# A change to a kernel

A Trainium2 kernel in raw Bass. Each change is traced through the code before it is run; then its result is given, and at the end why.

## The inputs

From the reference program:

~~~python
D_MODEL = 1024
BATCH = 1
SEQ = 256
DEPTH = 1
HEAD_DIM = 64
DIFF_WIDTH = D_MODEL // 2
DIFF_V_DIM = 2 * HEAD_DIM
N_DIFF_HEADS = DIFF_WIDTH // DIFF_V_DIM
MOBA_WIDTH = D_MODEL - DIFF_WIDTH
N_MOBA_HEADS = MOBA_WIDTH // HEAD_DIM
MIX_WIDTH = DIFF_WIDTH + MOBA_WIDTH
DQ_COLS = N_DIFF_HEADS * 2 * HEAD_DIM
DK_COLS = N_DIFF_HEADS * 2 * HEAD_DIM
DV_COLS = N_DIFF_HEADS * DIFF_V_DIM
MQ_COLS = N_MOBA_HEADS * HEAD_DIM
MK_COLS = N_MOBA_HEADS * HEAD_DIM
MV_COLS = N_MOBA_HEADS * HEAD_DIM
IN_WIDTH = DQ_COLS + DK_COLS + DV_COLS + MQ_COLS + MK_COLS + MV_COLS
Q_BLOCK = 128
MOBA_Q_BLOCK = 64
MOBA_BLOCK = 256
MOBA_TOPK = 3
N_BUCKETS = 32
MAX_DISTANCE = 128
N_BIAS_HEADS = N_DIFF_HEADS + N_MOBA_HEADS
N_GROUPS = 4
EXPERTS_PER_GROUP = 8
N_EXPERTS = N_GROUPS * EXPERTS_PER_GROUP
EXPERT_TOPK = 2
EXPERT_FF = D_MODEL // 2
EPS = 1e-6
NEG = -1e30
kernel_name = "hymba_diff_moba_hmoe_block"
_drawn_inputs = setup_inputs
def setup_inputs(seed: int = 0) -> dict:
    key = jax.random.key(seed)
    ks = jax.random.split(key, 24)
    f32 = jnp.float32
    nrm = lambda k, shape, s: jax.random.normal(k, shape, f32) * s
    gain = lambda k, shape: 1.0 + 0.05 * jax.random.normal(k, shape, f32)
    d = D_MODEL
    return {
        "x": nrm(ks[0], (BATCH, SEQ, d), 1.0),
        "c": nrm(ks[1], (BATCH, d), 1.0),
        "w_ada": nrm(ks[2], (DEPTH, d, 6 * d), 0.5 * d ** -0.5),
        "b_ada": nrm(ks[3], (DEPTH, 6 * d), 0.01),
        "pre_mix_gain": gain(ks[4], (DEPTH, d)),
        "post_mix_gain": gain(ks[5], (DEPTH, d)),
        "pre_ffn_gain": gain(ks[6], (DEPTH, d)),
        "post_ffn_gain": gain(ks[7], (DEPTH, d)),
        "w_in": nrm(ks[8], (DEPTH, d, IN_WIDTH), d ** -0.5),
        "lambda_q1": nrm(ks[9], (DEPTH, HEAD_DIM), 0.1),
        "lambda_k1": nrm(ks[10], (DEPTH, HEAD_DIM), 0.1),
        "lambda_q2": nrm(ks[11], (DEPTH, HEAD_DIM), 0.1),
        "lambda_k2": nrm(ks[12], (DEPTH, HEAD_DIM), 0.1),
        "diff_head_gain": gain(ks[13], (DEPTH, DIFF_V_DIM)),
        "w_out": nrm(ks[14], (DEPTH, MIX_WIDTH, d), MIX_WIDTH ** -0.5),
        "rel_bias": nrm(ks[15], (N_BUCKETS, N_BIAS_HEADS), 0.5),
        "w_group": nrm(ks[16], (DEPTH, d, N_GROUPS), d ** -0.5),
        "b_group": nrm(ks[17], (DEPTH, N_GROUPS), 0.01),
        "w_expert": nrm(ks[18], (DEPTH, d, N_EXPERTS), d ** -0.5),
        "b_expert": nrm(ks[19], (DEPTH, N_EXPERTS), 0.01),
        "w_gate": nrm(ks[20], (DEPTH, N_EXPERTS, d, EXPERT_FF), d ** -0.5),
        "w_up": nrm(ks[21], (DEPTH, N_EXPERTS, d, EXPERT_FF), d ** -0.5),
        "w_down": nrm(ks[22], (DEPTH, N_EXPERTS, EXPERT_FF, d), EXPERT_FF ** -0.5),
    }
def setup_inputs(seed=0):
    import zlib
    import numpy as np
    out = dict(_drawn_inputs(seed))
    spreads = {}
    factors = {'post_ffn_gain': 4.15,
     'lambda_q1': 8.0,
     'lambda_k1': 2.767,
     'b_group': 3.262,
     'b_expert': 2.959}
    for name, (base, spread) in spreads.items():
        noise = np.random.default_rng([zlib.crc32(name.encode()), seed]).standard_normal(out[name].shape)
        drawn = base * np.exp(spread * noise) if base else spread * noise
        out[name] = jnp.asarray(drawn.astype(out[name].dtype))
    for name, factor in factors.items():
        out[name] = (out[name] * factor).astype(out[name].dtype)
    return out
~~~

## The kernel

This version passes the check below. Parts that the changes do not touch are left out, as marked.

~~~python
import math
from contextlib import ExitStack
import concourse.bass as bass
from concourse import mybir
P = 128
SEQ, D = 256, 1024
TT = SEQ // P
DC = D // P
HEAD = 64
N_DIFF, N_MOBA = 4, 8
N_BIAS = N_DIFF + N_MOBA
PAIRS = N_DIFF + N_MOBA // 2
N_BUCKETS, MAX_DISTANCE = 32, 128
N_GROUPS, PER_GROUP = 4, 8
N_EXPERTS = N_GROUPS * PER_GROUP
FF = D // 2
# ... lines 17 to 19 left out
UW = 2048
RING = 12
AHEAD = 2
UPE = 6
SPLITS = 4
SLOTS = 64
PASSES = SEQ // SLOTS
LAST_PAIR = N_EXPERTS // 2 - 1
SPARE = UPE + 3
# ... lines 29 to 39 left out
UNIT_AT = {u: n for n, u in enumerate(UNITS)}
ADA_ORDER = [u for u in UNITS if u[0] == "ada"]
# ... lines 42 to 59 left out
def build(nc, x, c, w_ada, b_ada, pre_mix_gain, post_mix_gain, pre_ffn_gain, post_ffn_gain, w_in,
# ... lines 61 to 65 left out
    with ctx:
        def sb(name, shape, dt=f32, at=ctx):
            return at.enter_context(nc.sbuf_tensor(name, shape, dt))
        def sem(name):
            return ctx.enter_context(nc.semaphore(name))
        W, WL = [], []
        for slot in range(RING):
            with nc.sbuf_tensor(f"W{slot}", [P, UW], f32) as w:
                W.append(w)
            WL.append(sb(f"WL{slot}", [P, UW], f32r))
        X = sb("X", [P, TT, D])
        with nc.sbuf_tensor("Hn", [P, TT, D], f32) as h:
            Hn = h
        HnL = sb("HnL", [P, UW], f32r)
# ... lines 80 to 84 left out
        before = sb("before", [P, P])
        slot_no = sb("slot_no", [P, 2 * SLOTS])
        num32 = sb("num32", [P, TT, N_EXPERTS])
# ... lines 88 to 94 left out
        wr = sb("wr", [P, DC, N_GROUPS + N_EXPERTS])
        brow = sb("brow", [1, N_GROUPS + N_EXPERTS])
        LE = N_EXPERTS + 1
        PG = sb("PG", [P, LE, 4, TT])
        posm = PG[:, :, 0, :].rearrange("p e t -> p t e")
        def gates(part):
            return PG[:, 0:N_EXPERTS, 1 + part, :].rearrange("p e t -> p t e")
        cur = sb("cur", [P, 2, TT])
        cur16 = sb("cur16", [P, 2, 3, TT], bf16)
        gate16 = sb("gate16", [P, TT, N_EXPERTS], bf16)
        maxcnt = sb("maxcnt", [1, 1], i32)
        rt = sb("rt", [P, 10, TT, N_EXPERTS])
        logits = sb("logits", [P, TT, N_GROUPS + N_EXPERTS])
        early = ExitStack()
        toe = sb("toe", [P, N_BIAS, SEQ], at=early)
        S = sb("S", [P, 2, 2, 3 * P], at=early)
        PT = sb("PT", [P, 2, 3 * P], at=early)
        tabT = sb("tabT", [N_BIAS, N_BUCKETS], at=early)
        line = sb("line", [N_BIAS, 3 * P], at=early)
        gain = sb("gain", [P, 3, D], at=early)
        qkT = sb("qkT", [P, 16, SEQ], at=early)
        hT = sb("hT", [P, DC, SEQ], at=early)
        MOD = sb("MOD", [P, 6 * D], at=early)
# ... lines 118 to 123 left out
        WH = sb("WH", [P, SPLITS, UW], f32r)
# ... lines 125 to 130 left out
        YH = sb("YH", [P, D], f32r)
        YL = sb("YL", [P, D], f32r)
        OH = sb("OH", [P, 2, TT, 2 * SLOTS], bf16)
        ST = sb("ST", [P, 2, SEQ], f32r)
        gcol = sb("gcol", [P, 2])
        junk = W[0][:, 0:D]
        PS = ctx.enter_context(nc.psum_tensor("PS", [P, 8, 512], f32))
        OUT = PS[:, 0:4, :].rearrange("p (t n) f -> p t (n f)", t=TT)
        ACC = PS[:, 4:8, :].rearrange("p (t n) f -> p t (n f)", t=TT)
        line_dram = nc.dram_tensor("line_dram", [N_BIAS, 3 * P], f32).ap()
        unit_in = [sem(f"unit_in{s}") for s in range(RING)]
        spare_in = sem("spare_in")
        ada_used, first_used, win_used = sem("ada_used"), sem("first_used"), sem("win_used")
        c_mm, gain_mm, gcol_ready, scale_mm, scale_ready, shift_mm, shift_ready, hT_act, hT_dve = (
            sem(n) for n in ("c_mm", "gain_mm", "gcol_ready", "scale_mm", "scale_ready", "shift_mm", "shift_ready", "hT_act", "hT_dve"))
        xT_mm = sem("xT_mm")
        c_in, x_in, ada_b_in, ada_b_rest, pre_gain_in, gain_in, tab_in, lam_in = (
            sem(n) for n in ("c_in", "x_in", "ada_b_in", "ada_b_rest", "pre_gain_in", "gain_in", "tab_in", "lam_in"))
        router_in, hgain_in, line_out, toe_in = (sem(n) for n in ("router_in", "hgain_in", "line_out", "toe_in"))
        mod_zero, rest_zero, consts, table_set, pool_step = (sem(n) for n in ("mod_zero", "rest_zero", "consts", "table_set", "pool_step"))
        c_silu, mod_mm, mod_row = (sem(n) for n in ("c_silu", "mod_mm", "mod_row"))
        stat_sq, stat_std, stat_inv = sem("stat_sq"), sem("stat_std"), sem("stat_inv")
        h_ready, hT_mm, hT_ready = sem("h_ready"), sem("hT_mm"), sem("hT_ready")
        proj_ready, lam_sum, lam_exp, lam_ready = (sem(n) for n in ("proj_ready", "lam_sum", "lam_exp", "lam_ready"))
        score_mm, score_read, negmax, exp_ready, prob_ready = (sem(n) for n in ("score_mm", "score_read", "negmax", "exp_ready", "prob_ready"))
        pt_mm, pt_ready, pv_mm, y_ready = (sem(n) for n in ("pt_mm", "pt_ready", "pv_mm", "y_ready"))
        sq_mm, rms_ready, inv_rms, diag_ready, rms_mm, ydiff_ready = (
            sem(n) for n in ("sq_mm", "rms_ready", "inv_rms", "diag_ready", "rms_mm", "ydiff_ready"))
# ... lines 159 to 165 stand in the diff
            sem(n) for n in ("gu_read", "gt_mm", "silu_ready", "hid_step", "hid_ready"))
        zero_ready, xh_ready, part_ready, rest_ready, h3_ready = (
            sem(n) for n in ("zero_ready", "xh_ready", "part_ready", "rest_ready", "h3_ready"))
        yh_ready, yl_ready, scat_mm = sem("yh_ready"), sem("yl_ready"), sem("scat_mm")
        gu_half, down_half, yh_half, yl_half = sem("gu_half"), sem("down_half"), sem("yh_half"), sem("yl_half")
        cur_ready, pass_shift, final_row, stored = sem("cur_ready"), sem("pass_shift"), sem("final_row"), sem("stored")
        final_scaled = sem("final_scaled")
        gained, warm = sem("gained"), sem("warm")
        block = ctx.enter_context(nc.Block())
        def projection_bank(b, half):
            return 4 + half if b == 1 else half
        def value_bank(g):
            return 6 + g % 2 if g < N_DIFF else 6
        def output_chunk(g):
            return g if g < N_DIFF else 4 + g
        CHUNKS = 4
        ON_TENSOR = (2, 3)
        def first_done(part, j):
            before_shift = DC - len(ON_TENSOR)
            if part == 1:
                return 2 * (j + 1) - (len(ON_TENSOR) if 2 * j >= ON_TENSOR[0] else 0)
            return before_shift + 2 * (j + 1) + (CHUNKS - 1 if j == DC // 2 - 1 else 0)
        def by_pairs(eng, pair):
            pair(0)
            with eng.Fori(1, LAST_PAIR) as i:
                pair(i)
            pair(LAST_PAIR)
        def most_tokens(eng):
            eng.wait_ge(placed, 1)
            return eng.value_load(maxcnt[0:1, 0:1], min_val=0, max_val=SEQ)
        def more_passes(eng, most, one_pass, p=1):
            with eng.If(most > SLOTS * p):
                one_pass(p)
                if p + 1 < PASSES:
                    more_passes(eng, most, one_pass, p + 1)
        def all_passes(eng, one_pass):
            one_pass(0)
            more_passes(eng, most_tokens(eng), one_pass)
        def experts_before(i, odd, p):
            return i * 2 + (odd + N_EXPERTS * p)
        def units_before(i, odd, p, u):
            return i * (2 * UPE) + (UPE * odd + u + N_EXPERTS * UPE * p)
        def turn_in_pass(i, odd):
            return odd if isinstance(i, int) and i == 0 else 2
        def ahead(i, odd, u, p):
# ... lines 211 to 216 stand in the diff
            return p == 0 and isinstance(i, int) and i == 0 and UPE * odd + u == SPARE
        def unit_arrived(eng, i, odd, u, p):
            if is_spare(i, odd, u, p):
                eng.wait_ge(spare_in, 16)
                return
            fills = uses_of(BASE + UPE * odd + u) + (N_EXPERTS // 2) * p - (UPE * odd + u == SPARE)
            eng.wait_ge(unit_in[ring_slot(odd, u)], i * 16 + 16 * fills)
        def unit_source(e, u):
            if u < 4:
                w = (w_gate, w_up)[u // 2]
                v = w.rearrange("l e (h k p) f -> h (l e) p k f", p=P, h=2)[u % 2]
            else:
                v = w_down.rearrange("l e (h k p) f -> h (l e) p k f", p=P, h=2)[u - 4]
            return v[bass.ds(e, 1)].rearrange("a p k f -> p (a k) f")
        @block.sync
        def _(sp):
            def load(n, source):
                k = source.shape[1]
                sp.dma_start(W[slot_of(n)][:].rearrange("p (k f) -> p k f", k=k), source).then_inc(unit_in[slot_of(n)], 16)
            def wait_reader(n):
                kind, a, b = UNITS[n]
                if kind == "first" and a == 1 and 2 * b in ON_TENSOR:
                    sp.wait_ge(scale_mm, 1)
                elif kind == "first":
                    sp.wait_ge(first_used, first_done(a, b))
                elif kind == "ada":
                    sp.wait_ge(ada_used, ADA_ORDER.index(UNITS[n]) + 1)
                elif kind == "win":
# ... lines 245 to 247 left out
            for n, (kind, a, b) in enumerate(UNITS):
                if n >= RING:
                    wait_reader(n - RING)
                elif n >= AHEAD:
# ... lines 252 to 254 left out
                elif kind == "ada":
                    load(n, w_ada[0, b * P:(b + 1) * P, a * UW:(a + 1) * UW].rearrange("p (k f) -> p k f", k=1))
                elif kind == "win":
# ... lines 258 to 260 left out
            def stream(p):
                first = N_EXPERTS * p * UPE
                for u in range(2 * UPE):
                    if p == 0:
                        wait_reader(BASE + u - RING)
                    else:
                        sp.wait_ge(split_used, first + u + 1 - RING)
                    if p == 0 and u == SPARE:
                        load(BASE + u, unit_source(2 + u // UPE, u % UPE))
                    else:
                        load(BASE + u, unit_source(u // UPE, u % UPE))
                if p == 0:
                    sp.wait_ge(h3_ready, TT)
                    sp.dma_start(Hn[:].rearrange("p t (two f) -> p (t two) f", two=2), unit_source(SPARE // UPE, SPARE % UPE)).then_inc(spare_in, 16)
                    for u in range(2 * UPE):
                        if u != SPARE:
                            sp.wait_ge(split_used, u + 1)
                            load(BASE + u, unit_source(2 + u // UPE, u % UPE))
                with sp.Fori(2 if p == 0 else 1, N_EXPERTS // 2) as i:
                    for u in range(2 * UPE):
                        sp.wait_ge(split_used, i * (2 * UPE) + (first + u + 1 - RING))
                        load(BASE + u, unit_source(i * 2 + u // UPE, u % UPE))
# ... lines 283 to 291 left out
        def _(pool):
# ... lines 293 to 301 left out
            nc.gpsimd.iota(num32[:], pattern=[[0, TT], [1, N_EXPERTS]], base=-64, channel_multiplier=0,
# ... lines 303 to 319 left out
            pool.wait_ge(inv_rms, 1)
            n = N_DIFF * TT
            nc.gpsimd.tensor_tensor(diag, ident[:].rearrange("p (o q) -> p o q", o=1).to_broadcast([P, n, P]),
                                    st[:, 56:56 + n].rearrange("p (n o) -> p n o", o=1).to_broadcast([P, n, P]),
                                    ALU.mult).then_inc(diag_ready, 1)
            pool.wait_ge(gain_in, 48)
            pool.wait_ge(mod_row, 1)
            nc.gpsimd.tensor_tensor(MOD[:, 2 * D:3 * D], MOD[:, 2 * D:3 * D], gain[:, 1, :], ALU.mult).then_inc(gained, 1)
            pool.wait_ge(mod_row, 3)
            nc.gpsimd.tensor_tensor(MOD[:, 4 * D:5 * D], MOD[:, 4 * D:5 * D], gain[:, 2, :], ALU.mult).then_inc(gained, 1)
            pool.wait_ge(mod_row, 4)
            nc.gpsimd.tensor_tensor(G2[:], G2[:], MOD[:, 5 * D:], ALU.mult).then_inc(gained, 1)
            def column(e, buf):
                nc.gpsimd.tensor_copy(cur[:, buf, :], PG[:, bass.ds(e, 1), 0, :].rearrange("p e t -> p (e t)")).then_inc(cur_ready, 1)
            def prepare(e, buf, m, n):
                pool.wait_ge(cur_ready, m)
                if not isinstance(n, int) or n:
                    pool.wait_ge(onehot_ready, n * (TT + 1))
                column(e + 1, 1 - buf)
                for t in range(TT):
                    nc.gpsimd.tensor_scalar(OH[:, buf, t, :], slot_no[:], cur[:, buf, t:t + 1], None,
                                            ALU.is_equal).then_inc(onehot_ready, 1)
                nc.gpsimd.tensor_copy(cur16[:, buf, :, :], PG[:, bass.ds(e, 1), 1:4, :].rearrange("p e a t -> p (e a) t")).then_inc(onehot_ready, 1)
            def one_pass(p):
                at = (N_EXPERTS + 1) * p
                if p == 0:
                    pool.wait_ge(placed, 1)
                else:
# ... lines 348 to 361 stand in the diff
            def broadcast(row, n):
                return bass.AP(row.tensor, row.offset, [[0, P], [1, n]])
            with nc.allow_non_contiguous_dma(reason="small columns"):
                act.dma_start(cR, c.rearrange("b (k p) -> (b k) p", p=P)).then_inc(c_in, 16)
                act.dma_start(gainR, pre_mix_gain.rearrange("b (k p) -> (b k) p", p=P)).then_inc(pre_gain_in, 16)
                act.dma_start(scaleR, b_ada[:, D:2 * D].rearrange("b (k p) -> (b k) p", p=P)).then_inc(ada_b_in, 16)
                act.dma_start(shiftR, b_ada[:, 0:D].rearrange("b (k p) -> (b k) p", p=P)).then_inc(ada_b_in, 16)
                act.dma_start(X[:], x[0].rearrange("(t p) d -> p t d", p=P)).then_inc(x_in, 16)
                act.wait_ge(c_mm, 1)
                nc.scalar.activation(cS[:], PS[:, 0, 0:DC], ACT.Silu).then_inc(c_silu, 1)
                act.dma_start(tabT[:], rel_bias.rearrange("b h -> h b")).then_inc(tab_in, 16)
                act.wait_ge(rest_zero, 1)
                act.dma_start(MOD[0:1, 2 * D:], b_ada[:, 2 * D:]).then_inc(ada_b_rest, 16)
                act.wait_ge(gain_mm, 1)
                nc.scalar.copy(gcols[:], PS[:, 1, 0:DC]).then_inc(gcol_ready, 1)
            def root_mean(n, source, squares):
                nc.scalar.activation(squares, source, ACT.Square, accum_out=st[:, n:n + 1]).then_inc(stat_sq, 1)
                act.wait_ge(stat_sq, n + 1)
                nc.scalar.activation(st[:, n:n + 1], st[:, n:n + 1], ACT.Sqrt, bias=epsb[:], scale=1.0 / D).then_inc(stat_std, 1)
            act.wait_ge(x_in, 16)
            act.wait_ge(consts, 1)
            for t in range(TT):
                root_mean(t, X[:, t, :], Hn[:, t, :])
            for t in range(TT):
                act.wait_ge(stat_inv, t + 1)
                nc.scalar.mul(Hn[:, t, :], X[:, t, :], st[:, 48 + t:49 + t]).then_inc(h_ready, 1)
            act.wait_ge(xT_mm, 2 * TT)
            act.wait_ge(scale_ready, 1)
# ... lines 390 to 458 left out
            for g in range(N_DIFF, PAIRS):
# ... lines 460 to 470 left out
                into = MOD[:, part * D:(part + 1) * D]
                if part == 4:
                    nc.scalar.activation(into, PS[:, 0:2, :].rearrange("p b f -> p (b f)"), ACT.Identity,
                                         bias=ones[:, 0:1]).then_inc(mod_row, 1)
                else:
                    nc.scalar.copy(into, PS[:, 0:2, :].rearrange("p b f -> p (b f)")).then_inc(mod_row, 1)
# ... lines 477 to 480 left out
            for u in range(SPLITS):
                act.wait_ge(unit_in[ring_slot(0, u)], 16 * uses_of(BASE + u))
                nc.scalar.copy(WH[:, u, :], W[ring_slot(0, u)][:]).then_inc(hi_ready, 1)
# ... lines 484 to 507 left out
            def one_pass(p):
                if p:
                    act.wait_ge(scat_mm, N_EXPERTS * p)
                def split_high(i, odd, u):
                    if ahead(i, odd, u, p):
                        return
                    n = units_before(i, odd, p, u)
                    unit_arrived(act, i, odd, u, p)
                    if turn_in_pass(i, odd) or u >= SPLITS or p:
                        act.wait_ge(split_used, n + (1 - SPLITS))
                    source = Hn[:].rearrange("p t f -> p (t f)") if is_spare(i, odd, u, p) else W[ring_slot(odd, u)][:]
                    nc.scalar.copy(WH[:, (UPE * odd + u) % SPLITS, :], source).then_inc(hi_ready, 1)
                def output_high(buf, units):
                    act.wait_ge(split_used, units)
                    nc.scalar.mul(YH[:], PS[:, 2:4, :].rearrange("p b f -> p (b f)"),
                                  gcol[:, buf:buf + 1]).then_inc(yh_ready, 1)
                def tokens(n):
                    act.wait_ge(gather_mm, n + 1)
                    nc.scalar.copy(XT[:, :, 0, :], PS[:, 2, :].rearrange("p (k s) -> p k s", k=DC)).then_inc(xh_ready, 1)
                def gate_up(n):
                    act.wait_ge(split_used, n * UPE + 4)
                    nc.scalar.copy(GU[:], PS[:, 0:2, :].rearrange("p b f -> p (b f)")).then_inc(gu_read, 1)
                def last_half(n, half):
                    act.wait_ge(split_used, n * UPE + 2 * half + 2)
                    nc.scalar.copy(GU[:, half * FF:(half + 1) * FF], PS[:, half, :]).then_inc(gu_read if half else gu_half, 1)
                def last_output(half, units):
                    if half == 0:
                        act.wait_ge(down_half, p + 1)
                    else:
                        act.wait_ge(split_used, units)
                    nc.scalar.mul(YH[:, half * FF:(half + 1) * FF], PS[:, 2 + half, :], gcol[:, 1:2]).then_inc(yh_ready if half else yh_half, 1)
                def silu(n):
                    act.wait_ge(gt_mm, n + 1)
                    nc.scalar.activation(SG[:], PS[:, 0, 0:FC * SLOTS], ACT.Silu).then_inc(silu_ready, 1)
                def slots(n, buf, used):
                    act.wait_ge(prep_mm, n + 1)
                    if used:
                        act.wait_ge(scat_mm, n - 1)
                    nc.scalar.copy(ST[:, buf, :], PS[:, 1, :].bitcast(bf16)[:, 0:SEQ]).then_inc(scatT_ready, 1)
                    nc.scalar.copy(gcol[:, buf:buf + 1], PS[:, 1, SEQ:SEQ + 1]).then_inc(scatT_ready, 1)
                def pair(i):
                    for odd in (0, 1):
                        n = experts_before(i, odd, p)
# ... lines 551 to 560 stand in the diff
                        if turn:
                            output_high(1 - odd, units_before(i, odd, p, 0))
                        for u in (3, 4):
                            split_high(i, odd, u)
                        if is_last(i, odd):
                            last_half(n, 0)
                        split_high(i, odd, 5)
                        if is_last(i, odd):
                            last_half(n, 1)
                by_pairs(act, pair)
                end = N_EXPERTS * (p + 1)
                silu(end - 1)
                nc.scalar.activation(st[:, 14:15], epsb[:], ACT.Sqrt).then_inc(warm, 1)
                last_output(0, UPE * end)
                last_output(1, UPE * end)
                if p:
                    act.wait_ge(scat_mm, end)
            most = most_tokens(act)
            one_pass(0)
            more_passes(act, most, one_pass)
            act.wait_ge(scat_mm, N_EXPERTS)
            root_mean(6, ACC[:, 0, :], junk)
            act.wait_ge(final_scaled, 1)
            root_mean(7, ACC[:, 1, :], junk)
        @block.vector
        def _(dve):
            steps = [0]
            def link(ins):
# ... lines 589 to 591 left out
            def ada(n):
                _, a, k = ADA_ORDER[n]
                at = UNIT_AT[ADA_ORDER[n]]
                dve.wait_ge(unit_in[slot_of(at)], 16 * uses_of(at))
# ... lines 596 to 598 left out
                nc.vector.scalar_tensor_tensor(m, W[slot_of(at)][:, :], cS[:, k:k + 1], m,
                                               ALU.mult, ALU.add).then_inc(ada_used, 1)
            first_ops = [0]
            def first(part, k, begin, end):
                at = UNIT_AT["first", part, k // 2]
                dve.wait_ge(unit_in[slot_of(at)], 16)
# ... lines 605 to 608 left out
                if k == 0:
                    nc.vector.tensor_scalar(m, W[slot_of(at)][:, begin:end], cS[:, k:k + 1], None, ALU.mult).then_inc(first_used, 1)
                    return
                nc.vector.scalar_tensor_tensor(m, W[slot_of(at)][:, (k % 2) * D + begin:(k % 2) * D + end], cS[:, k:k + 1], m,
# ... lines 613 to 645 left out
            link(nc.vector.tensor_tensor(st[:, 12:13], st[:, 11:12], st[:, 10:11], ALU.subtract))
# ... lines 647 to 666 left out
            def probabilities(g):
# ... lines 668 to 674 left out
                for t, cols in ((0, slice(0, P)), (1, slice(P, 3 * P))):
                    for m in range(2):
# ... lines 677 to 683 left out
                        elif m == 1:
# ... lines 685 to 715 left out
            for u in range(SPLITS):
                dve.wait_ge(hi_ready, u + 1)
                nc.vector.tensor_tensor(WL[ring_slot(0, u)][:], W[ring_slot(0, u)][:], WH[:, u, :].bitcast(f32),
                                        ALU.subtract).then_inc(lo_ready, 1)
# ... lines 720 to 735 left out
            for t in range(TT):
                dve.wait_ge(hT_mm, 2 * (t + 1))
                dve.wait_ge(part_ready, t + 1)
                nc.vector.tensor_tensor(Hn[:, t, :], Hn[:, t, :], H3[:, 0, t, :], ALU.subtract).then_inc(rest_ready, 1)
# ... lines 740 to 756 left out
            nc.vector.tensor_tensor(g4(0), G, spread(gm, N_GROUPS), ALU.subtract).then_inc(group_sub, 1)
# ... lines 758 to 764 left out
            o1 = first_of(R[4], m1, 5, N_EXPERTS)
            link(nc.vector.scalar_tensor_tensor(R[7], o1, 3.0 * NEG, R[4], ALU.mult, ALU.add))
            link(nc.vector.tensor_reduce(m2, R[7], AX.X, ALU.max))
            nc.vector.tensor_tensor(d, m2, m1, ALU.subtract).then_inc(pair_sub, 1)
            o2 = first_of(R[7], m2, 8, N_EXPERTS)
# ... lines 770 to 774 left out
            link(nc.vector.tensor_scalar(t1, d, 1.0, None, ALU.add))
            link(nc.vector.reciprocal(t1, t1))
            link(nc.vector.tensor_tensor(t1, t1, gw, ALU.mult))
            link(nc.vector.tensor_tensor(d, d, t1, ALU.mult))
            link(nc.vector.tensor_tensor(R[6], o1, spread(t1, N_EXPERTS), ALU.mult))
            link(nc.vector.tensor_tensor(R[9], o2, spread(d, N_EXPERTS), ALU.mult))
            link(nc.vector.memset(PG[:], -1.0))
            link(nc.vector.memset(PG[:, :, 1:4, :], 0.0))
            link(nc.vector.tensor_tensor(R[3], R[6], R[9], ALU.add))
            for part in range(3):
                if part < 2:
                    link(nc.vector.tensor_copy(gate16[:], R[3]))
                    link(nc.vector.tensor_copy(gates(part), gate16[:]))
                    link(nc.vector.tensor_tensor(R[3], R[3], gates(part), ALU.subtract))
                else:
                    link(nc.vector.tensor_copy(gates(part), R[3]))
            dve.wait_ge(routed, 1)
            dve.wait_ge(pos_mm, 1)
            place = PS[:, 1, 0:TT * N_EXPERTS].rearrange("p (t n) -> p t n", t=TT)
            link(nc.vector.scalar_tensor_tensor(R[1], place, 1.0, R[2], ALU.add, ALU.mult))
            link(nc.vector.tensor_scalar(posm[:, :, 0:N_EXPERTS], R[1], -1.0, None, ALU.add))
            nc.vector.tensor_reduce(maxcnt[:], PS[0:1, 1, 64:64 + N_EXPERTS], AX.X, ALU.max).then_inc(placed, 1)
            for t in range(TT):
                dve.wait_ge(part_ready, TT + t + 1)
                nc.vector.tensor_tensor(H3[:, 2, t, :], Hn[:, t, :], H3[:, 1, t, :], ALU.subtract).then_inc(h3_ready, 1)
            def one_pass(p):
                if p:
                    dve.wait_ge(scat_mm, N_EXPERTS * p)
# ... lines 803 to 809 stand in the diff
                    source, low = W[ring_slot(odd, u)][:], WL[ring_slot(odd, u)][:]
                    if is_spare(i, odd, u, p):
                        source, low = Hn[:].rearrange("p t f -> p (t f)"), HnL[:]
                    nc.vector.tensor_tensor(low, source,
                                            WH[:, (UPE * odd + u) % SPLITS, :].bitcast(f32), ALU.subtract).then_inc(lo_ready, 1)
                def output_low(buf, done):
                    dve.wait_ge(yh_ready, done)
                    nc.vector.scalar_tensor_tensor(YL[:], PS[:, 2:4, :].rearrange("p b f -> p (b f)"), gcol[:, buf:buf + 1],
                                                   YH[:].bitcast(f32), ALU.mult, ALU.subtract).then_inc(yl_ready, 1)
                def last_output(half, done):
                    cols = slice(half * FF, (half + 1) * FF)
                    if half == 0:
                        dve.wait_ge(yh_half, p + 1)
                    else:
                        dve.wait_ge(yh_ready, done)
                    nc.vector.scalar_tensor_tensor(YL[:, cols], PS[:, 2 + half, :], gcol[:, 1:2], YH[:, cols].bitcast(f32),
                                                   ALU.mult, ALU.subtract).then_inc(yl_ready if half else yl_half, 1)
                def tokens_low(n):
                    dve.wait_ge(xh_ready, n + 1)
                    nc.vector.tensor_tensor(XT[:, :, 1, :], PS[:, 2, :].rearrange("p (k s) -> p k s", k=DC),
                                            XT[:, :, 0, :].bitcast(f32), ALU.subtract).then_inc(xt_ready, 1)
                def hidden(n):
                    whole = HID[:].rearrange("p k s -> p (k s)")
                    dve.wait_ge(silu_ready, n + 1)
                    nc.vector.tensor_tensor(HT[:, :, 0, :], SG[:].rearrange("p (k s) -> p k s", k=FC),
                                            PS[:, 0, FC * SLOTS:].rearrange("p (k s) -> p k s", k=FC), ALU.mult).then_inc(hid_step, 1)
                    nc.vector.tensor_tensor(whole, SG[:], PS[:, 0, FC * SLOTS:], ALU.mult).then_inc(hid_step, 1)
                    dve.wait_ge(hid_step, n * 2 + 2)
                    nc.vector.tensor_tensor(HT[:, :, 1, :], HID[:], HT[:, :, 0, :].bitcast(f32), ALU.subtract).then_inc(hid_ready, 1)
                def pair(i):
                    for odd in (0, 1):
# ... lines 841 to 845 left out
                        for u in (0, 1, 2):
                            split_low(i, odd, u)
                        if turn:
                            output_low(1 - odd, n)
                        for u in (3, 4):
                            split_low(i, odd, u)
                        if is_last(i, odd):
                            hidden(n)
                        split_low(i, odd, 5)
                by_pairs(dve, pair)
                last_output(0, N_EXPERTS * (p + 1))
                last_output(1, N_EXPERTS * (p + 1))
                if p:
                    dve.wait_ge(scat_mm, N_EXPERTS * (p + 1))
# ... lines 860 to 862 left out
            dve.wait_ge(scat_mm, N_EXPERTS)
# ... lines 864 to 875 left out
        def _(pe):
            def arrived(unit):
                at = UNIT_AT[unit]
                pe.wait_ge(unit_in[slot_of(at)], 16 * uses_of(at))
# ... lines 880 to 904 left out
            for k in ON_TENSOR:
                at = UNIT_AT["first", 1, k // 2]
                pe.wait_ge(unit_in[slot_of(at)], 16)
                for col in range(DC):
                    nc.tensor.matmul(PS[:, 2, col:col + 1], W[slot_of(at)][:, (k % 2) * D + col * P:(k % 2) * D + (col + 1) * P], cS[:, k:k + 1],
# ... lines 910 to 929 left out
            def first_projection():
                for upper in range(2):
                    arrived(("win", 0, upper))
                    w = W[slot_of(UNIT_AT["win", 0, upper])]
# ... lines 934 to 944 left out
            def projection(b, half):
# ... lines 946 to 949 left out
                w = [W[slot_of(UNIT_AT["win", b, k // 4])][:, (k % 4) * 512:(k % 4 + 1) * 512] for k in range(DC)]
# ... lines 951 to 1055 left out
            def project_out(t, rows, begin, end):
                for k in rows:
                    arrived(("wout", k // 2, 0))
                    for half in range(2):
                        wo = W[slot_of(UNIT_AT["wout", k // 2, 0])][:, (k % 2) * D + half * 512:(k % 2) * D + half * 512 + 512]
# ... lines 1061 to 1084 left out
            E = N_EXPERTS
# ... lines 1086 to 1095 left out
            def one_pass(p):
# ... lines 1097 to 1100 left out
                    for k in range(DC):
                        for t in range(TT):
                            for part in range(3):
                                last = nc.tensor.matmul(PS[:, 2, k * SLOTS:(k + 1) * SLOTS], H3[:, part, t, k * P:(k + 1) * P],
                                                        OH[:, buf, t, 0:SLOTS], start=(t == 0 and part == 0),
                                                        stop=(t == TT - 1 and part == 2))
                    last.then_inc(gather_mm, 1)
                def transpose_gate_up(n, blocks=range(2 * FC)):
                    pe.wait_ge(gu_read, n + 1)
                    for q in blocks:
                        last = nc.tensor.matmul(PS[:, 0, q * SLOTS:(q + 1) * SLOTS], GU[:, q * P:(q + 1) * P], stack2[:],
                                                start=True, stop=True)
                    last.then_inc(gt_mm, 1)
                def prepare(n, buf):
                    pe.wait_ge(onehot_ready, (n + 1) * (TT + 1))
                    for t in range(TT):
                        nc.tensor.transpose(PS[:, 1, :].bitcast(bf16)[:, t * P:(t + 1) * P], OH[:, buf, t, :], ident16[:])
                    for t in range(TT):
                        for part in range(3):
                            last = nc.tensor.matmul(PS[:, 1, SEQ:SEQ + 1], OH[:, buf, t, :], cur16[:, buf, part, t:t + 1],
                                                    start=(t == 0 and part == 0), stop=(t == TT - 1 and part == 2))
                    last.then_inc(prep_mm, 1)
                def scatter(n, buf):
                    for y, ready in ((YH, yh_ready), (YL, yl_ready)):
                        pe.wait_ge(ready, n + 1)
                        for t in range(TT):
                            for half in range(2):
                                last = nc.tensor.matmul(PS[:, 4 + 2 * t + half, :], ST[:, buf, t * P:(t + 1) * P],
# ... lines 1129 to 1137 stand in the diff
                            last = nc.tensor.matmul(PS[:, bank, :], lhsT, w[:, q * 512:(q + 1) * 512],
                                                    start=begin, stop=end)
                    last.then_inc(split_used, 1)
                def transpose_last_gate():
                    pe.wait_ge(gu_half, p + 1)
                    for q in range(FC):
                        nc.tensor.matmul(PS[:, 0, q * SLOTS:(q + 1) * SLOTS], GU[:, q * P:(q + 1) * P], stack2[:],
                                         start=True, stop=True)
                def last_down(n):
                    pe.wait_ge(hid_ready, n + 1)
# ... lines 1148 to 1154 stand in the diff
                                    at = kk * D + half * FF
                                    last = nc.tensor.matmul(PS[:, 2 + half, :], HT[:, k, :, :].rearrange("p a s -> p (a s)"),
                                                            w[:, at:at + FF], start=(k == 0 and high), stop=(k == FC - 1 and not high))
                        if half == 0:
                            last.then_inc(down_half, 1)
                    last.then_inc(split_used, 2)
                def last_scatter(n):
                    for half in range(2):
                        for y, ready, part in ((YH, yh_ready, yh_half), (YL, yl_ready, yl_half)):
                            if half == 0:
                                pe.wait_ge(part, p + 1)
                            else:
                                pe.wait_ge(ready, n + 1)
                            for t in range(TT):
                                last = nc.tensor.matmul(PS[:, 4 + 2 * t + half, :], ST[:, 1, t * P:(t + 1) * P],
                                                        y[:, half * FF:(half + 1) * FF],
                                                        start=False, stop=True, skip_group_check=True)
                    last.then_inc(scat_mm, 1)
                def gate_up(n, i, odd):
                    pe.wait_ge(xt_ready, n + 1)
                    pe.wait_ge(scatT_ready, n * 2 + 2)
                    for u in range(4):
                        if u == 3 and is_last(i, odd):
                            transpose_last_gate()
                        def into(q, high):
# ... lines 1180 to 1194 stand in the diff
                        turn = turn_in_pass(i, odd)
                        gather(n, odd, turn)
                        if turn:
                            transpose_gate_up(n - 1)
                        prepare(n, odd)
                        if turn == 2:
# ... lines 1201 to 1207 stand in the diff
                transpose_gate_up(end - 1, range(FC, 2 * FC))
                scatter(end - 2, 0)
                last_down(end - 1)
                last_scatter(end - 1)
            all_passes(pe, one_pass)
_INS = ["x", "c", "w_ada", "b_ada", "pre_mix_gain", "post_mix_gain", "pre_ffn_gain", "post_ffn_gain", "w_in",
        "lambda_q1", "lambda_k1", "lambda_q2", "lambda_k2", "diff_head_gain", "w_out", "rel_bias",
        "w_group", "b_group", "w_expert", "b_expert", "w_gate", "w_up", "w_down"]
_OUT = ((1, 256, 1024), "float32")
def kernel(**inputs):
    import numpy as _np
    import concourse.bacc as _bacc
    from concourse import mybir as _mybir
    from concourse.bass_utils import run_bass_kernel_spmd as _run
    nc = _bacc.Bacc("TRN2", target_bir_lowering=False, num_devices=1)
    arrays, args = {}, []
    for name in _INS:
        a = _np.ascontiguousarray(inputs[name])
        arrays[f"in_{name}_dram"] = a
        args.append(nc.dram_tensor(f"in_{name}_dram", a.shape, _mybir.dt.from_np(a.dtype), kind="ExternalInput").ap())
    args.append(nc.dram_tensor("out_0_dram", _OUT[0], _mybir.dt.from_np(_np.dtype(_OUT[1])), kind="ExternalOutput").ap())
    build(nc, *args)
    r = _run(nc, [arrays], core_ids=[0])
    return r.results[0]["out_0_dram"]
~~~

## The check

Each version is built for the chip and then run in the instruction-level simulator with its race detector on. The run must end, and the outputs must be finite and agree with the reference within bounds. A version can fail by a data race, a semaphore race, a deadlock, NaN or inf, wrong values, a read of memory that it has not written, or a refusal by the build. The simulator fills memory that was never written with NaN and refuses most reads of bytes that still belong to an earlier tile.

## Change 1, to the kernel above

~~~diff
--- before.py
+++ after.py
@@ -159,7 +159,7 @@
         out_mm, x2_ready, logit_mm, dve_step = (sem(n) for n in ("out_mm", "x2_ready", "logit_mm", "dve_step"))
         group_sub, group_exp, pair_sub, pair_exp = (sem(n) for n in ("group_sub", "group_exp", "pair_sub", "pair_exp"))
         routed, pos_mm, placed = (sem(n) for n in ("routed", "pos_mm", "placed"))
-        hi_ready, lo_ready, split_used = sem("hi_ready"), sem("lo_ready"), sem("split_used")
+        hi_ready, lo_ready, split_used, pool_lo = sem("hi_ready"), sem("lo_ready"), sem("split_used"), sem("pool_lo")
         onehot_ready, prep_mm, gather_mm, scatT_ready, xt_ready = (
             sem(n) for n in ("onehot_ready", "prep_mm", "gather_mm", "scatT_ready", "xt_ready"))
         gu_read, gt_mm, silu_ready, hid_step, hid_ready = (
@@ -211,6 +211,12 @@
             return isinstance(i, int) and i == 0 and odd == 0 and u < SPLITS and p == 0
         def is_last(i, odd):
             return isinstance(i, int) and i == LAST_PAIR and odd == 1
+        POOL_UNIT = 4
+        def on_pool(odd, u):
+            return odd == 1 and u == POOL_UNIT
+        def low_before(i, odd, p, u):
+            of_pair = UPE * odd + u - (1 if odd and u > POOL_UNIT else 0)
+            return i * (2 * UPE - 1) + (of_pair + (N_EXPERTS // 2) * (2 * UPE - 1) * p)
         def ring_slot(odd, u):
             return slot_of(BASE + UPE * odd + u)
         def is_spare(i, odd, u, p):
@@ -348,14 +354,22 @@
                     pool.wait_ge(pass_shift, p)
                     pool.wait_ge(prep_mm, N_EXPERTS * p)
                     pool.wait_ge(cur_ready, at)
+                def split_low(i):
+                    n = units_before(i, 1, p, POOL_UNIT)
+                    pool.wait_ge(hi_ready, n + 1)
+                    nc.gpsimd.tensor_tensor(WL[ring_slot(1, POOL_UNIT)][:], W[ring_slot(1, POOL_UNIT)][:],
+                                            WH[:, (UPE + POOL_UNIT) % SPLITS, :].bitcast(f32), ALU.subtract).then_inc(pool_lo, 1)
                 column(0, 0)
                 prepare(0, 0, at + 1, N_EXPERTS * p)
                 prepare(1, 1, at + 2, N_EXPERTS * p + 1)
                 with pool.Fori(1, N_EXPERTS // 2) as i:
                     for odd in (0, 1):
                         n = experts_before(i, odd, p)
+                        if odd == 0:
+                            split_low(i - 1)
                         pool.wait_ge(prep_mm, n - 1)
                         prepare(i * 2 + odd, odd, i * 2 + (odd + 1 + at), n)
+                split_low(LAST_PAIR)
             all_passes(pool, one_pass)
         @block.scalar
         def _(act):
@@ -551,10 +565,10 @@
                         turn = turn_in_pass(i, odd)
                         if turn:
                             gate_up(n - 1)
+                        split_high(i, odd, 0)
                         tokens(n)
                         if turn:
                             silu(n - 1)
-                        split_high(i, odd, 0)
                         split_high(i, odd, 1)
                         slots(n, odd, turn == 2 or p)
                         split_high(i, odd, 2)
@@ -803,7 +817,7 @@
                     dve.wait_ge(onehot_ready, (TT + 1) * N_EXPERTS * p)
                     nc.vector.tensor_scalar(PG[:, :, 0, :], PG[:, :, 0, :], -float(SLOTS), None, ALU.add).then_inc(pass_shift, 1)
                 def split_low(i, odd, u):
-                    if ahead(i, odd, u, p):
+                    if ahead(i, odd, u, p) or on_pool(odd, u):
                         return
                     n = units_before(i, odd, p, u)
                     dve.wait_ge(hi_ready, n + 1)
@@ -1129,9 +1143,14 @@
                                                         y[:, half * 512:half * 512 + 512],
                                                         start=False, stop=True, skip_group_check=True)
                     last.then_inc(scat_mm, 1)
-                def unit(n, at, spare, outs):
+                def unit(n, at, spare, outs, i, odd, u):
                     for high in (True, False):
-                        pe.wait_ge(hi_ready if high else lo_ready, n + 1)
+                        if high:
+                            pe.wait_ge(hi_ready, n + 1)
+                        elif on_pool(odd, u):
+                            pe.wait_ge(pool_lo, i + ((N_EXPERTS // 2) * p + 1))
+                        else:
+                            pe.wait_ge(lo_ready, low_before(i, odd, p, u) + 1)
                         w = WH[:, at % SPLITS, :] if high else (HnL if spare else WL[ring_slot(0, at)])[:]
                         for q in range(4):
                             bank, lhsT, begin, end = outs(q, high)
@@ -1148,7 +1167,12 @@
                     for half in range(2):
                         for u in (4, 5):
                             for high in (True, False):
-                                pe.wait_ge(hi_ready if high else lo_ready, n * UPE + u + 1)
+                                if high:
+                                    pe.wait_ge(hi_ready, n * UPE + u + 1)
+                                elif on_pool(1, u):
+                                    pe.wait_ge(pool_lo, (N_EXPERTS // 2) * (p + 1))
+                                else:
+                                    pe.wait_ge(lo_ready, low_before(LAST_PAIR, 1, p, u) + 1)
                                 w = WH[:, (UPE + u) % SPLITS, :] if high else WL[ring_slot(0, UPE + u)][:]
                                 for kk in range(2):
                                     k = 2 * (u - 4) + kk
@@ -1180,15 +1204,15 @@
                             k = 4 * (u % 2) + q
                             return (u // 2, XT[:, k, :, :].rearrange("p a s -> p (a s)"),
                                     k == 0 and high, k == DC - 1 and not high)
-                        unit(n * UPE + u, UPE * odd + u, is_spare(i, odd, u, p), into)
-                def down(n, odd):
+                        unit(n * UPE + u, UPE * odd + u, is_spare(i, odd, u, p), into, i, odd, u)
+                def down(n, odd, i):
                     pe.wait_ge(hid_ready, n + 1)
                     for u in (4, 5):
                         def into(q, high):
                             k = 2 * (u - 4) + q // 2
                             return (2 + q % 2, HT[:, k, :, :].rearrange("p a s -> p (a s)"),
                                     k == 0 and high, k == FC - 1 and not high)
-                        unit(n * UPE + u, UPE * odd + u, False, into)
+                        unit(n * UPE + u, UPE * odd + u, False, into, i, odd, u)
                 def pair(i):
                     for odd in (0, 1):
                         n = experts_before(i, odd, p)
@@ -1201,7 +1225,7 @@
                             scatter(n - 2, odd)
                         if turn:
                             pe.wait_ge(xt_ready, n + 1)
-                            down(n - 1, 1 - odd)
+                            down(n - 1, 1 - odd, i if odd else i - 1)
                         gate_up(n, i, odd)
                 by_pairs(pe, pair)
                 end = N_EXPERTS * (p + 1)
~~~

### Trace

1. The hunks in the diff's order.
 - Semaphore `pool_lo` is added.
 - `POOL_UNIT = 4`, `on_pool` and `low_before` are added; they touch indices only.
 - Pool gets `split_low`, which reads W and WH, writes WL and raises `pool_lo`. It is called with `i - 1` in the Fori and once with `LAST_PAIR` at the end.
 - In ScalarE's pair, `split_high(i, odd, 0)` moves ahead of `tokens(n)` and `silu(n - 1)`.
 - VectorE's `split_low` returns early for the Pool unit, so `lo_ready` rises 11 times a pair instead of 12.
 - On TensorE, `unit` and `last_down` wait on the new counts, and `gate_up`, `down` and the `down` call pass `i, odd, u`.

2. Does `low_before` agree with what VectorE increments? Its printed order is u = 0..5 for odd 0, then odd 1, skipping u = 4 of odd 1.
 - Pair 0, p = 0: units 0-3 are raised earlier, `for u in range(SPLITS)` giving 4, and `ahead` suppresses them in the pair. Units 4 and 5 then make 5 and 6, and odd 1 gives 7, 8, 9, 10 for u = 0..3 and 11 for u = 5.
 - `low_before(0,1,0,5)` is 6+5-1 = 10, plus 1 gives 11. `low_before(0,1,0,3)+1` is 10.
 - Pair 7, odd 0, u = 4: 77+4+1 = 82, and 77 earlier increments plus five agree.
 - Pair 15, u = 5: 165+10+1 = 176 = 16·11. Pass 1 starts at 176.
 The counts match, and VectorE alone raises this semaphore in the printed lines.

3. Does `pool_lo` match? Pool runs `split_low(i - 1)` for i = 1..15, so pairs 0..14, then `split_low(LAST_PAIR)`: 16 per pass.
 - For an odd expert, TensorE reaches `down(n - 1, 1 - odd, i if odd else i - 1)` with odd = 0. At i = 1 the wait is 0+1 = 1; at i = 8 it is 8; at i = 15 it is 15.
 - The last expert goes through `last_down`, whose wait is 16·(p+1).
 - With odd = 1 the call is `down(n - 1, 0, i)`, where `on_pool(0, 4)` is false, so `lo_ready` is used for pair i. That is expert 2i, the right one.
 - `gate_up` has u at most 3 and never meets the Pool unit.

4. Which bytes does the Pool operation touch? Unit 10 of the pair uses ring slot `ring_slot(1, 4)` and WH slot (6+4)%4 = 2.
 - `W` is opened in a `with` that ends before `WL` is allocated, so the two are evidently meant to share a slot's bytes and the subtraction works in place, as VectorE's did.
 - Are input and output aligned elementwise? Both are full [P, 2048] with four-byte elements, so each core rewrites its own partition at the offset it read.
 - All operands are SBUF. The Trainium skill's GPSIMD page bars only PSUM among the memories there and describes how an elementwise `tensor_tensor` runs on it. Whether the builder takes an f32r output from this engine the skill does not say; the operand shapes and element sizes are those of the VectorE form.
 - `SPARE` is 9, so unit 10 is never the unit held in Hn, and the direct `W[...]` source is right for i = 0 too.

5. Are W and WH written before Pool reads them? `pool.wait_ge(hi_ready, n + 1)` has n = 10 for pair 0, so it waits for 11. ScalarE raises `hi_ready` in unit order after `unit_arrived`, and its copy has by then read W and written WH slot 2. Pair 14 gives 14·12+10+1 = 179, the increment of that same unit. ScalarE's read of W therefore precedes the in-place overwrite.

6. Can anything overwrite W, WL or WH while Pool still reads?
 - The next writer of WH slot 2 is unit 14, where ScalarE waits `split_used` ≥ 14-3 = 11, meaning unit 10 is used.
 - The sync refill waits `split_used` of the same unit: `u + 1` = 11 for the second load, and 24+10+1-12 = 23 for i = 2.
 - TensorE raises `split_used` for the unit after both its high and low parts, and the low part waits `pool_lo`. Pool's read and write therefore finish first.
 - In the other direction, Pool's in-place write follows TensorE's old read of the slot through the DMA's `split_used` wait, the unit's arrival and `hi_ready`.
 - For the last unit, `last_down` waits `pool_lo` before both halves, and its increment of 2 comes after. The final `junk` write into W[0] follows `scat_mm`, which lies behind that.

7. Does Pool's new wait close a cycle? At i, Pool holds `prepare(2i)` until `hi_ready` reaches unit (i-1, 1, 4).
 - ScalarE reaches it in expert n = 2i-1 after `slots(n)`, which needs `prep_mm`, hence `onehot_ready` for expert 2i-1. Pool produced that in its preceding iteration, or in the prelude for expert 1.
 - It also needs `output_high` at `split_used` 6n, which is `down(n-1)`, an even expert on `lo_ready` alone.
 - Finally it needs `split_used` 6n+1, the first unit of `gate_up(n)`. None of this needs the one-hot of expert 2i.
 - For i = 1: expert 1, `split_used` 6 and 7, with one-hots 0 and 1 already made.
 - TensorE then waits in expert 2i for the one-hots, which follow `split_low(i - 1)`, so the `pool_lo` wait in `down` is already met.
 - At the end, Pool's `split_low(15)` needs the `split_high` of u = 4, which precedes `last_half`. The prepares are all issued by then.
 The chain runs forward only.

8. Does moving `split_high(i, odd, 0)` ahead of `tokens(n)` wait on something later? It waits `split_used` ≥ 6n-3, while the preceding `gate_up(n - 1)` has already waited 6(n-1)+4 = 6n-2.
 - For n = 1 that is 3 against 4. For i = 0, odd 0, p = 0 it returns through `ahead`. At a later pass the whole previous pass is used, since `scat_mm` was waited.
 - The DMA for unit 6n needs use of unit 6n-12 and the sync queue's earlier refills, none of which needs `tokens(n)`.
 - The move touches only W and WH. `tokens` keeps its `gather_mm` wait and bank 2 read. `silu` keeps `gt_mm` and bank 0.

9. Was some PSUM order carried only by the removed `lo_ready` increment of unit 10? TensorE's `down` writes banks 2 and 3.
 - VectorE's read of bank 2 in `tokens_low(n)` is closed by `pe.wait_ge(xt_ready, n + 1)` before `down`.
 - VectorE's reads of banks 2:4 in `output_low` are closed by `yl_ready` in `scatter`.
 - Bank 0 in `hidden` is closed by `hid_ready`.
 - `last_down` starts with `hid_ready`, and the `lo_ready` wait of unit 5 remains. The start of `last_down` after `scatter(end - 2, 0)` keeps its `yl_ready`.
 The removed increment carried no order of its own.

10. Pass boundaries: `split_low(LAST_PAIR)` comes before Pool's next `pass_shift` wait. VectorE's shift needs `scat_mm` and `onehot_ready`, and `scat_mm` follows `pool_lo`. In pass 1, `n` is offset by 192 and `pool_lo` by 16, consistently. Is the loop expression `i - 1` usable? The passing code already forms `n - 1` and multiplies such sums by constants.

11. The forecast is that the version passes. The riskiest new access is Pool's in-place write of `WL[ring_slot(1, 4)]` beside ScalarE's read and the DMA refill. The `hi_ready` wait closes the first, and `pool_lo` inside `unit` before `split_used` closes the second. What remains is whether the builder accepts f32r on Pool, and the left-out lines 841-845 and 1097-1100.

Verdict before the run: it passes the check (chance of passing: 88 in 100).

### Result

The version passed the check. It also gave the right result on a Trainium2 chip.

## Why change 1 passed

A near version read memory that it had not written, or went out of bounds:

~~~text
RuntimeError: Attempt to read data for sbuf tensor HnL (id: 32) accessed memory that's potentially conflicting with
  - Hn (line 77, 
~~~

From that version to this one:

~~~diff
--- before.py
+++ after.py
@@ -212,5 +212,5 @@
         def is_last(i, odd):
             return isinstance(i, int) and i == LAST_PAIR and odd == 1
-        POOL_UNIT = 3
+        POOL_UNIT = 4
         def on_pool(odd, u):
             return odd == 1 and u == POOL_UNIT
@@ -366,10 +366,8 @@
                     for odd in (0, 1):
                         n = experts_before(i, odd, p)
-                        pool.wait_ge(prep_mm, n - 1)
-                        if odd == 0:
-                            pass
-                        prepare(i * 2 + odd, odd, i * 2 + (odd + 1 + at), n)
                         if odd == 0:
                             split_low(i - 1)
+                        pool.wait_ge(prep_mm, n - 1)
+                        prepare(i * 2 + odd, odd, i * 2 + (odd + 1 + at), n)
                 split_low(LAST_PAIR)
             all_passes(pool, one_pass)
@@ -1170,5 +1168,10 @@
                         for u in (4, 5):
                             for high in (True, False):
-                                pe.wait_ge(hi_ready if high else lo_ready, n * UPE + u + 1 if high else low_before(LAST_PAIR, 1, p, u) + 1)
+                                if high:
+                                    pe.wait_ge(hi_ready, n * UPE + u + 1)
+                                elif on_pool(1, u):
+                                    pe.wait_ge(pool_lo, (N_EXPERTS // 2) * (p + 1))
+                                else:
+                                    pe.wait_ge(lo_ready, low_before(LAST_PAIR, 1, p, u) + 1)
                                 w = WH[:, (UPE + u) % SPLITS, :] if high else WL[ring_slot(0, UPE + u)][:]
                                 for kk in range(2):
~~~

The place most easily broken is the source and destination of Pool's subtraction. In pair 0 of pass 0, unit `SPARE = UPE + 3`, which is 9, is held in `Hn`. ScalarE and VectorE branch on `is_spare`, and TensorE takes `(HnL if spare else WL[ring_slot(0, at)])`. Pool's `split_low` has no such branch and always uses `W` and `WL`. `POOL_UNIT = 4` makes Pool's unit 6 + 4 = 10, so the spare stays with VectorE, which writes `HnL`.

In the near version `POOL_UNIT = 3` gives 6 + 3 = 9. VectorE skips it through `on_pool`, and Pool writes the `WL` of unit 9's ring slot, `ring_slot(1, 3)`. `pool_lo` still rises, so the counts allow TensorE to read an `HnL` that nothing wrote, over bytes `Hn` filled. The message names `HnL` and `Hn`; the only printed read of `HnL` is the low-part matmul of unit 9. The deciding rule comes from the code: the low part must be written under the name the matmul reads. The simulator's refusal is the message's.

On a chip the near version would multiply unit 9's full weights as its low part, and Pool would overwrite `ring_slot(1, 3)`, which already holds pair 1's weights. Wrong values follow from the code; not run.

Unit 10 is otherwise closed by `pool.wait_ge(hi_ready, n + 1)` before the subtraction and by TensorE's `pool_lo` wait before `split_used` frees the slot.

The trace in hindsight. The forecast was right. Step 4 decided it: "`SPARE` is 9, so unit 10 is never the unit held in Hn". Steps 2 and 3 hold on recount: 11 `lo_ready` and 1 `pool_lo` increment a pair, 176 and 16 a pass. Steps 5 to 8 recount correctly too: 179, 11, 23, and 6n-3 against 6n-2.



The build's acceptance settles step 4's doubt about an f32r output on Pool, and step 10's about `i - 1` as a loop expression. Steps 4 and 10 had left both partly to inference. Step 11 names lines 841-845 and 1097-1100 as unseen; the pass shows no fault there in the simulator.

To carry over. When one unit of a split loop moves to another engine, check whether that unit's index meets a special case, such as a spare buffer, which the old engine's code handled and the new engine's code does not. Compare the name the consumer reads with the name the new producer writes.
